# A change to a kernel

A Trainium2 kernel in raw Bass. Each change is traced through the code before it is run; then its result is given, and at the end why.

## The inputs

From the reference program:

~~~python
D_MODEL = 1024
BATCH = 1
SEQ = 256
DEPTH = 2
N_BRANCH = 4
ROPE_THETA = 500000.0
NORM_EPS = 1e-6
NEG_INF = -1e30
QBLOCK = 128
MAX_POS_OFFSET = 1024
A_GROUPS = 4
A_GROUP_DIM = 64
A_WIDTH = A_GROUPS * A_GROUP_DIM
A_CHUNK = 128
B_HEADS = 4
B_HEAD_DIM = 64
B_WIDTH = B_HEADS * B_HEAD_DIM
B_ROT_DIM = B_HEAD_DIM // 4
MOBA_BLOCK = 256
MOBA_TOPK = 3
MOBA_QCHUNK = 64
C_HEADS = 4
C_Q_RANK = 192
C_KV_RANK = 128
C_NOPE_DIM = 64
C_ROPE_DIM = 32
C_V_DIM = 64
C_QK_DIM = C_NOPE_DIM + C_ROPE_DIM
C_WIDTH = C_HEADS * C_V_DIM
D_WIDTH = 256
D_CONV = 31
FFN_DIM = 2816
N_EXPERTS = 8
TOP_K = 2
EXPERT_DIM = 1408
EXPERT_ROWS = 512
N_DENSE = (DEPTH + 1) // 2
N_MOE = DEPTH // 2
GATE_COLS = N_BRANCH * D_MODEL
A_COLS = 2 * A_WIDTH
B_COLS = 3 * B_WIDTH
C_COLS = C_Q_RANK + C_KV_RANK + C_ROPE_DIM
D_COLS = 2 * D_WIDTH
IN_COLS = GATE_COLS + A_COLS + B_COLS + C_COLS + D_COLS
kernel_name = 'hybrid_gated_gmlp_moba_mla_conv_moe_trunk'
~~~

The reference program's inputs, by name, type and shape:

~~~text
x: float32 [1, 256, 1024]
positions: int32 [1, 256]
attn_norm: float32 [2, 1024]
ffn_norm: float32 [2, 1024]
w_in: float32 [2, 1024, 6240]
a_ln_g: float32 [2, 256]
a_ln_b: float32 [2, 256]
a_ws: float32 [2, 4, 128, 128]
a_bs: float32 [2, 4, 128]
b_qn: float32 [2, 64]
b_kn: float32 [2, 64]
c_cq_norm: float32 [2, 192]
c_ckv_norm: float32 [2, 128]
c_w_uq: float32 [2, 192, 384]
c_w_ukv: float32 [2, 128, 512]
c_qn: float32 [2, 96]
c_kn: float32 [2, 96]
d_conv_w: float32 [2, 31, 256]
d_conv_b: float32 [2, 256]
d_ln_g: float32 [2, 256]
d_ln_b: float32 [2, 256]
w_branch: float32 [2, 4, 256, 1024]
w_out: float32 [2, 1024, 1024]
ffn_w_gate: float32 [1, 1024, 2816]
ffn_w_up: float32 [1, 1024, 2816]
ffn_w_down: float32 [1, 2816, 1024]
moe_router: float32 [1, 1024, 8]
moe_router_b: float32 [1, 8]
moe_w_gate: float32 [1, 8, 1024, 1408]
moe_w_up: float32 [1, 8, 1024, 1408]
moe_w_down: float32 [1, 8, 1408, 1024]
~~~

## The kernel

This version passes the check below. Parts that the changes do not touch are left out, as marked.

~~~python
from contextlib import ExitStack
import numpy as np
import concourse.bass as bass
from concourse import mybir
F32 = mybir.dt.float32
F32R = mybir.dt.float32r
I32 = mybir.dt.int32
U32 = mybir.dt.uint32
ALU = mybir.AluOpType
ACT = mybir.ActivationFunctionType
AX_X = mybir.AxisListType.X
P = 128
# ... lines 13 to 19 left out
HEADS = 4
# ... lines 21 to 39 left out
PIECE = 2048
HALF = PIECE // 2
RING = 3
ERING = 6
# ... lines 44 to 48 left out
MIX_PIECES = W0 + 4
PARTS = 6
FWIDTHS = [512] * (FFN // 512) + [FFN % 512]
FLAST = len(FWIDTHS) - 1
FDOWN = FFN // (2 * P)
FPIECES = sum(n // P for n in FWIDTHS) + FDOWN
FFN_BASE = MIX_PIECES
MOE_BASE = 2 * MIX_PIECES + FPIECES
ESTEPS = [512, 512, 384]
ES = len(ESTEPS)
PASS_PIECES = 18
# ... lines 60 to 63 left out
OFFSET = -MOE_BASE % RING
RANK0 = -1024.0
def ffn_piece(kind, i, part=0):
    first = FFN_BASE if i == 0 else FFN_BASE + 4 + 6 * (i - 1)
    parts = FWIDTHS[i] // 256 if kind != "d" else 0
    if kind == "d":
        if i == FLAST:
            return FFN_BASE + FPIECES - 1
        return FFN_BASE + 4 + 6 * i + 2 * (FWIDTHS[i + 1] // 256) + part
    return first + (parts if kind == "u" else 0) + part
def gate_piece(j):
    return GATE0 + 3 * j
def branch_piece(j):
    return GATE0 + 3 * j + 2
def piece_half(s):
    if s < GATE0:
        return 2 * CHUNKS[s // 2][1]
    return HALF // 2 if s < W0 and (s - GATE0) % 3 == 2 else HALF
def h_order(k):
    return [(m, g) for g in range(2) for m in range(MT)] if k == 0 else [(m, g) for m in range(MT) for g in range(2)]
def h_count(k, m, g):
    return 4 * k + h_order(k).index((m, g)) + 1
def h_bank(k, m, g):
    if k % 2 == 0:
        return 4 + m + 2 * g
    return m if g else 4 + m
def sum_bank(k, m, c):
    return 2 * m + c if k % 2 == 0 else 2 + 4 * m + c
ORDER = [(kind, 0, part) for kind in "gu" for part in range(2)]
for _s in range(1, ES):
    ORDER += [(kind, _s, part) for kind in "gu" for part in range(2)]
    ORDER += [("d", _s - 1, part) for part in range(2)]
ORDER += [("d", ES - 1, part) for part in range(2)]
def expert_half(j):
    kind, st, part = ORDER[j]
# ... lines 99 to 104 stand in the diff
          'moe_w_gate', 'moe_w_up', 'moe_w_down']
N_PARAM = 17
def build_trunk(nc, a, out):
    with ExitStack() as ctx:
        base = (nc.sbuf_base + 63) // 64 * 64
        top = [base]
        def place(name, shape, dt=F32):
            n = 4 * int(np.prod(shape[1:]))
            t = nc.alloc_sbuf_tensor_at(name, shape, dt, offset=top[0])
            top[0] += (n + 31) // 32 * 32
            return t
        x = place("x", [P, MT, D])
        h = place("h", [P, MT * D])
        hTh = place("hTh", [P, KD, T], F32R)
        hTl = place("hTl", [P, KD, T], F32R)
        oTh = place("oTh", [P, NB, 2, T], F32R)
        oTl = place("oTl", [P, NB, 2, T], F32R)
        ring = [place(f"ring{i}", [P, PIECE]) for i in range(RING)]
        whi = [place(f"whi{i}", [P, HALF], F32R) for i in range(PARTS)]
        wlo = [place(f"wlo{i}", [P, HALF], F32R) for i in range(PARTS)]
        ym = place("ym", [P, MT, D])
        gain = place("gain", [P, D])
        ident = place("ident", [P, P])
        tri384 = place("tri384", [P, 384])
        upper = place("upper", [P, P])
        ranker = place("ranker", [P, P], F32R)
        ones = place("ones", [P, P], F32R)
        mean_w = place("mean_w", [P, P])
        eps = place("eps", [P, 1])
        wr = place("wr", [P, KD, NE])
        rbias = place("rbias", [P, NE])
        wrp = place("wrp", [P, KD, 2 * NE], F32R)
        wrh, wrl = wrp[:, :, 0:NE], wrp[:, :, NE:2 * NE]
        fold = place("fold", [P, NE])
        tab = place("tab", [P, 4, PASSES])
# ... lines 140 to 182 left out
        ering = ring + [place(f"ring{i}", [P, PIECE]) for i in range(RING, ERING)]
# ... lines 184 to 211 left out
        tkeep = place("tkeep", [P, 2, MT])
        tweight = place("tweight", [P, 2, MT])
        trowi = place("trowi", [P, 2, MT], I32)
        rowmark = place("rowmark", [P, 1])
        prod = place("prod", [P, 3, 4, NE])
        prefix = place("prefix", [P, NE, NE])
        cnt = place("cnt", [P, NE])
        over = place("over", [P, NE])
        oidx = place("oidx", [P, NE])
        sel = place("sel", [P, 3, NE])
        eprod = place("eprod", [P, 3, NE])
        eidf = place("eidf", [P, PASSES])
        eidi = place("eidi", [P, PASSES], I32)
        lastf = place("lastf", [P, 3])
        lasti = place("lasti", [P, 2], I32)
        top[0] = max(end, top[0])
        print("mixer end", end, "moe end", top[0], "base", shared)
        assert top[0] <= nc.sbuf_usable_end, (top[0], nc.sbuf_usable_end)
        ystage = gain
        yrows = nc.dram_tensor("yrows", (PASSES * P, D), F32).ap()
        ypass = yrows.rearrange("(e p) d -> e p d", p=P)
        tokrow = [[t[:, m, :].bitcast(F32) for m in range(MT)] for t in (htokh, htokl)]
        hm = h[:, :].rearrange("p (m d) -> p m d", m=MT)
        scr0, scr1 = h[:, 0:D], h[:, D:2 * D]
        probs = h[:, 0:HEADS * 384].rearrange("p (h k) -> p h k", h=HEADS)
        cT = pT[:, 0:2, :].rearrange("p h k -> p (h k)").rearrange("p (c t) -> p c t", t=T)
        dsum, dsqsum, dsd = pT[:, 1, 0:T], pT[:, 2, 0:T], pT[:, 3, 0:T]
        yTh = oTh[:, :, :, :].rearrange("p n k t -> p (n k) t")
        yTl = oTl[:, :, :, :].rearrange("p n k t -> p (n k) t")
        ysq = ym[:, :, :].rearrange("p m d -> p (m d)")
        cn = scr1[:, 0:MT * 320].rearrange("p (m c) -> p m c", m=MT)
        kc = scr1[:, 0:MT * HEADS * C_QK].rearrange("p (m c) -> p m c", m=MT)
        bank = [ctx.enter_context(nc.psum_tensor(f"bank{i}", [P, 512], F32)) for i in range(8)]
        def sem(name):
            return ctx.enter_context(nc.semaphore(name))
# ... lines 247 to 253 stand in the diff
        gain0_in, gain_in, gain_free = sem("gain0_in"), sem("gain_in"), sem("gain_free")
        param_in = sem("param_in")
        layer_done = sem("layer_done")
        x_new = sem("x_new")
        rms_root, rstd_ready, h_ready = sem("rms_root"), sem("rstd_ready"), sem("h_ready")
        hT_mm, hT_hi, hT_lo = sem("hT_mm"), sem("hT_hi"), sem("hT_lo")
        prj_ev = sem("prj_ev")
        wprep_mm, wprep_ev = sem("wprep_mm"), sem("wprep_ev")
        ang_ready, trig_ready = sem("ang_ready"), sem("trig_ready")
        c_sq, cms, cms_root, cn_ready = sem("c_sq"), sem("cms"), sem("cms_root"), sem("cn_ready")
        cnT_mm, cnT_ev = sem("cnT_mm"), sem("cnT_ev")
        up_mm, up_ev = sem("up_mm"), sem("up_ev")
        qms, qms_root, cqk_ready = sem("qms"), sem("qms_root"), sem("cqk_ready")
        b_sq, bms, bms_root, bqk_ready = sem("b_sq"), sem("bms"), sem("bms_root"), sem("bqk_ready")
        qT_mm, qT_ev = sem("qT_mm"), sem("qT_ev")
        sc_mm, sc_ev, mx_ready, ex_done, pn_ready = (sem("sc_mm"), sem("sc_ev"), sem("mx_ready"), sem("ex_done"),
                                                     sem("pn_ready"))
        pT_mm, pT_ev = sem("pT_mm"), sem("pT_ev")
        o_mm = [sem(f"o_mm{n}") for n in range(NB)]
        o_hi = [sem(f"o_hi{n}") for n in range(NB)]
        o_lo = [sem(f"o_lo{n}") for n in range(NB)]
        glu_ready, zT_mm = sem("glu_ready"), sem("zT_mm")
        ams, ams_root, vln_ready = sem("ams"), sem("ams_root"), sem("vln_ready")
        az_mm, az_ev = sem("az_mm"), sem("az_ev")
        conv_ready, dmean_mm, dsq_ready, dvar_mm, dms_root = (
            sem("conv_ready"), sem("dmean_mm"), sem("dsq_ready"), sem("dvar_mm"), sem("dms_root"))
        dlin_ready, dsig_ready, do_ready = sem("dlin_ready"), sem("dsig_ready"), sem("do_ready")
        gate_sig = sem("gate_sig")
        br_ev = sem("br_ev")
        zpad_ready = sem("zpad_ready")
        tile_done = sem("tile_done")
        yT_mm, yT_hi, yT_lo = sem("yT_mm"), sem("yT_hi"), sem("yT_lo")
        sig_ready, act_ready = sem("sig_ready"), sem("act_ready")
        aT_mm, aT_hi, aT_lo = sem("aT_mm"), sem("aT_hi"), sem("aT_lo")
        router_in, tok_hi, tok_lo, wr_hi, wr_lo = (sem("router_in"), sem("tok_hi"), sem("tok_lo"), sem("wr_hi"),
                                                   sem("wr_lo"))
        ranker_ready = sem("ranker_ready")
        lg_mm, lgT_ev, lgT_mm, wtop_ready, member_ready, rank_mm, tab_ready = (
            sem("lg_mm"), sem("lgT_ev"), sem("lgT_mm"), sem("wtop_ready"), sem("member_ready"), sem("rank_mm"),
            sem("tab_ready"))
        rounds_ready = sem("rounds_ready")
        e_sig, e_act = sem("e_sig"), sem("e_act")
        wslot_ready, diff_ready = sem("wslot_ready"), sem("diff_ready")
        e_aT_mm, e_aT_hi, e_aT_lo = sem("e_aT_mm"), sem("e_aT_hi"), sem("e_aT_lo")
        pick_ready, rows_ready, pick_mm, pickT_ev = sem("pick_ready"), sem("rows_ready"), sem("pick_mm"), sem("pickT_ev")
        gat_mm, gat_hi, gat_lo = sem("gat_mm"), sem("gat_hi"), sem("gat_lo")
        y_mm, y_hi, y_lo = sem("y_mm"), sem("y_hi"), sem("y_lo")
        sca_mm, sca_add = sem("sca_mm"), sem("sca_add")
        y_out, fill_in, rows_landed, trow_ready = sem("y_out"), sem("fill_in"), sem("rows_landed"), sem("trow_ready")
        tokrow_in = [sem(f"tokrow_in{i}") for i in range(2 * MT)]
        class Piece:
            def __init__(self, first, i=0, per_round=0, experts=False):
                self.number = first + per_round * i
                self.first = first
                if experts:
                    j = first - MOE_BASE
                    self.slot = j % ERING
                    before = len([q for q in range(MOE_BASE) if (q + OFFSET) % RING == self.slot])
                    self.landed = 16 * (PASS_PIECES // ERING) * i + 16 * (before + j // ERING + 1)
                    self.raw = ering[self.slot]
                    self.depth = ERING
                else:
                    self.slot = (first + OFFSET) % RING
                    self.landed = (16 * (per_round // RING) * i
                                   + 16 * ((first - (self.slot - OFFSET) % RING) // RING + 1))
                    self.raw = ring[self.slot]
                    self.depth = RING
# ... lines 321 to 328 stand in the diff
        def split_lo(eng, pc, n=HALF, halves=(0, 1)):
            for hf in halves:
                eng.wait_ge(hi_done, 2 * pc.number + hf + 1)
                q = pc.part(hf)
                nc.vector.tensor_tensor(wlo[q][:, 0:n], pc.raw[:, hf * n:(hf + 1) * n],
                                        whi[q][:, 0:n].bitcast(F32), ALU.subtract).then_inc(lo_done, 1)
        def w_half(eng, pc, hf, n, cols):
            eng.wait_ge(lo_done, 2 * pc.number + hf + 1)
            q = pc.part(hf)
            return (whi[q][:, 0:n].rearrange("p (k c) -> p k c", c=cols),
                    wlo[q][:, 0:n].rearrange("p (k c) -> p k c", c=cols))
        def mm3(o, sh, sl, wh, wl, start, stop):
            nc.tensor.matmul(o, sh, wh, start=start, stop=False)
            nc.tensor.matmul(o, sh, wl, start=False, stop=False)
            return nc.tensor.matmul(o, sl, wh, start=False, stop=stop)
        def mixer_pieces(l):
            b = (MIX_PIECES + FPIECES) * l
            return [Piece(b + i) for i in range(MIX_PIECES)]
        def after_mixer(l, j):
            return Piece(FFN_BASE + j) if l == 0 else Piece(MOE_BASE + j, 0, PASS_PIECES, experts=True)
        n_chunk = len(CHUNKS)
        block = ctx.enter_context(nc.Block())
        @block.sync
        def _(sp):
            sp.dma_start(x[:, 0, :], a['x'][0, 0:P, :]).then_inc(x_in[0], 16)
# ... lines 354 to 363 stand in the diff
                for ci, (c0, n) in enumerate(CHUNKS):
                    for part in range(2):
                        fetch(pcs[2 * ci + part], w[:, 4 * part:4 * part + 4, GATES + c0:GATES + c0 + n], 4, n)
                for j in range(STEPS):
                    n, c = BRANCH_ORDER[j // 2], j % 2
                    g0 = D * n + 512 * c
                    for part in range(2):
                        fetch(pcs[gate_piece(j) + part], w[:, 4 * part:4 * part + 4, g0:g0 + 512], 4, 512)
                    wb = a['w_branch'][l, n].rearrange("(k p) n -> p k n", p=P)
                    fetch(pcs[branch_piece(j)], wb[:, :, 512 * c:512 * (c + 1)], 2, 512)
                wo = a['w_out'][l].rearrange("(k p) n -> p k n", p=P)
                for j in range(4):
                    fetch(pcs[W0 + j], wo[:, 2 * j:2 * j + 2, :], 2, D)
            wg = a['ffn_w_gate'][0].rearrange("(k p) n -> p k n", p=P)
            wu = a['ffn_w_up'][0].rearrange("(k p) n -> p k n", p=P)
            wd = a['ffn_w_down'][0].rearrange("(s k p) n -> s p k n", p=P, k=2)
            mixer_stream(0)
            for i, n in enumerate(FWIDTHS):
                for kind, w in (("g", wg), ("u", wu)):
                    for part in range(n // 256):
                        k = KD * 256 // n
                        fetch(Piece(ffn_piece(kind, i, part)), w[:, k * part:k * part + k, 512 * i:512 * i + n], k, n)
                if i:
                    for part in range(2):
                        fetch(Piece(ffn_piece("d", i - 1, part)), wd[2 * (i - 1) + part], 2, D)
            fetch(Piece(ffn_piece("d", FLAST)), wd[FDOWN - 1], 2, D)
            mixer_stream(1)
            eg = a['moe_w_gate'][0].rearrange("e (k p) n -> e p k n", p=P)
            eu = a['moe_w_up'][0].rearrange("e (k p) n -> e p k n", p=P)
            ed = a['moe_w_down'][0].rearrange("e (k p) n -> e p k n", p=P)
            def expert_stream(p, e):
                sp.wait_ge(lo_done, 2 * MOE_BASE)
                for j, (kind, st, part) in enumerate(ORDER):
                    n = ESTEPS[st]
                    pc = Piece(MOE_BASE + j, p, PASS_PIECES, experts=True)
                    if j == RING:
                        sp.wait_ge(layer_done, 2)
                    if kind == "d":
                        k0 = 512 // P * st + 2 * part
                        nk = n // P - 2 if part else 2
                        src = ed[bass.ds(e, 1), :, k0:k0 + nk, :].rearrange("e p k n -> (e p) k n")
                        fetch(pc, src, nk, D)
                    else:
                        w = eg if kind == "g" else eu
                        src = w[bass.ds(e, 1), :, 4 * part:4 * part + 4, 512 * st:512 * st + n]
                        fetch(pc, src.rearrange("e p k n -> (e p) k n"), 4, n)
            with sp.Fori(0, NE - 1) as p:
                expert_stream(p, p)
            sp.wait_ge(tab_ready, 1)
            last_pass = sp.value_load(lasti[0:1, 0:1], min_val=NE - 1, max_val=PASSES - 1)
            with sp.Fori(NE - 1, last_pass + 1) as p:
                e = sp.value_load(eidi[0:1, bass.ds(p, 1)], min_val=0, max_val=NE - 1)
                expert_stream(p, e)
            for c in range(2):
                for m in range(MT):
                    cols = slice(512 * c, 512 * (c + 1))
                    sp.wait_ge(sca_add, 2 * c + m + 1)
                    sp.dma_start(out[0, P * m:P * (m + 1), cols], x[:, m, cols]).then_inc(out_done, 16)
            sp.wait_ge(out_done, 64)
        @block.gpsimd
        def _(pool):
            pool.dma_start(posi[:, :], a['positions'][0].rearrange("(m p) -> p m", p=P),
                           allow_slow_non_contiguous=True).then_inc(pos_in, 16)
            def load_gain(k):
                pool.wait_ge(gain_free, 2 * k)
                src = a['attn_norm' if k % 2 == 0 else 'ffn_norm'][k // 2:k // 2 + 1, :]
                pool.dma_start(gain[:, :], src.to_broadcast([P, D])).then_inc(gain_in, 16)
            def row(dst, src, slow=False):
                pool.dma_start(dst, src, allow_slow_non_contiguous=slow).then_inc(param_in, 16)
            def load_params(l):
                def vec(name):
                    return a[name][l:l + 1, :]
                for i, w in enumerate('qk'):
                    row(bgain[:, i, :], vec(f'b_{w}n').to_broadcast([P, HD]))
                    row(cqkgain[:, i, :], vec(f'c_{w}n').to_broadcast([P, C_QK]))
                row(cngain[:, 0:CQ], vec('c_cq_norm').to_broadcast([P, CQ]))
                row(cngain[:, CQ:CQ + CKV], vec('c_ckv_norm').to_broadcast([P, CKV]))
                row(again[:, 0, :], vec('a_ln_g').to_broadcast([P, BW]))
                row(again[:, 1, :], vec('a_ln_b').to_broadcast([P, BW]))
                row(wsr[:, :, :], a['a_ws'][l].rearrange("g t s -> t g s"))
                row(abs_[:, :], a['a_bs'][l].rearrange("g t -> t g"), slow=True)
                row(uq[:, 0, :], a['c_w_uq'][l, 0:P, :])
                row(uq[0:CQ - P, 1, :], a['c_w_uq'][l, P:CQ, :])
                row(ukv[:, :], a['c_w_ukv'][l])
                row(cwr[0:D_CONV, :], a['d_conv_w'][l])
                for i, name in enumerate(('d_conv_b', 'd_ln_g', 'd_ln_b')):
                    row(dcol[:, i, :], a[name][l].rearrange("(c p) -> p c", p=P), slow=True)
            nc.gpsimd.memset(ident[:, :], 0.0).then_inc(pool_seq, 1)
            nc.gpsimd.memset(tri384[:, :], 0.0).then_inc(pool_seq, 1)
            nc.gpsimd.memset(upper[:, :], 1.0).then_inc(pool_seq, 1)
            nc.gpsimd.memset(ones[:, :].bitcast(F32), 1.0)
            nc.gpsimd.memset(fold[:, :], 0.0)
            nc.gpsimd.memset(mean_w[:, :], 1.0 / BW)
            nc.gpsimd.memset(eps[:, :], EPS)
            for i in range(16):
                nc.gpsimd.memset(inv[:, i:i + 1], float(np.float32(THETA) ** np.float32(-2.0 * i / 32)))
            pool.wait_ge(pool_seq, 3)
            nc.gpsimd.affine_select(out=ident[:, :], in_=ident[:, :], compare_op=ALU.not_equal, fill=1.0, base=0,
                                    pattern=[[-1, P]], channel_multiplier=1)
            for c in (0, 256):
                nc.gpsimd.affine_select(out=tri384[:, c:c + P], in_=tri384[:, c:c + P], compare_op=ALU.is_ge,
# ... lines 465 to 471 stand in the diff
            pool.wait_ge(pool_seq, 4)
            nc.gpsimd.affine_select(out=fold[:, :], in_=fold[:, :], compare_op=ALU.not_equal, fill=1.0, base=0,
                                    pattern=[[-1, NE]], channel_multiplier=1).then_inc(pool_seq, 1)
            pool.wait_ge(pool_seq, 5)
            nc.gpsimd.affine_select(out=fold[:, :], in_=fold[:, :], compare_op=ALU.not_equal, fill=1.0, base=-NE,
                                    pattern=[[-1, NE]], channel_multiplier=1)
            nc.gpsimd.affine_select(out=before_e[:, :, :], in_=before_e[:, :, :], compare_op=ALU.is_gt, fill=0.0,
# ... lines 479 to 485 stand in the diff
            load_gain(2)
            load_gain(3)
            for e in range(NE - 1, PASSES):
                pool.dma_start(ypass[e].rearrange("p (k c) -> p k c", c=P),
                               ones[:, :].bitcast(F32).unsqueeze(1).to_broadcast([P, D // P, P])).then_inc(fill_in, 16)
            pool.wait_ge(fill_in, 16 * (PASSES - NE + 1))
            pool.wait_ge(trow_ready, 1)
            pool.wait_ge(rows_landed, 1)
            for c in range(2):
                for m in range(MT):
                    pool.indirect_dma_start(tokrow[c][m], None, yrows,
                                            bass.IndirectOffsetOnAxis(ap=trowi[:, c, m:m + 1], axis=0)
                                            ).then_inc(tokrow_in[MT * c + m], 16)
        @block.tensor
        def _(pe):
            def idle_products(n):
                for _ in range(n):
                    nc.tensor.matmul(bank[3][:, 0:P], ident[:, :], upper[:, :], start=True, stop=True)
            def transposed_h(k, groups=None):
                for m, g in groups or h_order(k):
                    pe.wait_ge(h_ready, h_count(k, m, g))
                    for j in range(4):
                        last = nc.tensor.transpose(bank[h_bank(k, m, g)][:, P * j:P * (j + 1)],
                                                   hm[:, m, P * (4 * g + j):P * (4 * g + j + 1)], ident[:, :])
                    last.then_inc(hT_mm, 1)
            def prep(l):
                pe.wait_ge(param_in, 16 * N_PARAM * (l + 1))
                pe.wait_ge(hT_lo, 8 * l + 4)
                for g in range(4):
                    nc.tensor.transpose(bank[7][:, P * g:P * (g + 1)], wsr[:, g, :], ident[:, :])
                for c in range(2):
                    last = nc.tensor.transpose(bank[6][:, 32 * c:32 * c + D_CONV], cwr[0:D_CONV, P * c:P * (c + 1)],
                                               ident[0:D_CONV, 0:D_CONV])
                last.then_inc(wprep_mm, 1)
            def c_latent_T(l):
# ... lines 521 to 528 left out
            def c_up(l):
                pe.wait_ge(cnT_ev, l + 1)
                pe.wait_ge(wprep_ev, l + 1)
                for m in range(MT):
                    t = slice(P * m, P * (m + 1))
# ... lines 534 to 538 left out
            def c_qkT(l):
                pe.wait_ge(cqk_ready, l + 1)
                pe.wait_ge(az_ev, l + 1)
                for w, src in enumerate((ctq, kc)):
                    if w:
                        pe.wait_ge(o_lo[0], l + 1)
                    for hd in range(HEADS):
                        for m in range(MT):
                            b = bank[4 + 2 * w + hd // 2]
                            o = T * (hd % 2) + P * m
                            last = nc.tensor.transpose(b[0:C_QK, o:o + P], src[:, m, C_QK * hd:C_QK * (hd + 1)],
# ... lines 550 to 623 left out
            def d_mean(l, src, ready, done, b):
                pe.wait_ge(ready, l + 1)
                nc.tensor.matmul(bank[b][:, 0:T], mean_w[:, :], src, start=True, stop=True).then_inc(done, 1)
            def by_tokens(pc, hn, n, per_half, out_bank, norm, part):
                w = []
                for m in range(MT):
                    pe.wait_ge(hT_lo, 4 * norm + 2 * m + part + 1)
                    t = slice(P * m, P * (m + 1))
# ... lines 632 to 642 left out
            def tile_by_tile(pc, k, tokens, norm):
                w = [w_half(pe, pc, hf, HALF, D) for hf in range(2)]
                for m in range(MT):
                    for c in range(2):
                        for hf in range(2):
                            sh, sl = tokens(m, hf)
                            o = slice(512 * c, 512 * (c + 1))
# ... lines 650 to 657 left out
            def mixer(l):
                pcs = mixer_pieces(l)
                def columns(s, part, n, b):
                    for hf in range(2):
                        wh, wl = w_half(pe, pcs[s], hf, 2 * n, n)
                        for i in range(2):
                            k = 4 * part + 2 * hf + i
                            for m in range(MT):
                                t = slice(P * m, P * (m + 1))
# ... lines 667 to 669 left out
                def branch(j):
# ... lines 671 to 677 left out
                    for k in range(2):
                        wh, wl = w_half(pe, pcs[branch_piece(j)], k, 512, 512)
                        for m in range(MT):
                            t = slice(P * m, P * (m + 1))
# ... lines 682 to 693 left out
                def out_piece(j):
# ... lines 695 to 699 left out
                    for hf in range(2):
                        wh, wl = w_half(pe, pcs[W0 + j], hf, HALF, D)
                        k = 2 * j + hf
                        for m in range(MT):
                            t = slice(P * m, P * (m + 1))
# ... lines 705 to 771 left out
            def ffn():
                def gate_up(kind, i, b):
                    n = FWIDTHS[i]
                    kk = HALF // n
                    for part in range(n // 256):
                        pc = Piece(ffn_piece(kind, i, part))
                        if kind == "g" and i == 0:
                            by_tokens(pc, HALF, n, kk, b, 1, part)
                            continue
                        for hf in range(2):
                            wh, wl = w_half(pe, pc, hf, HALF, n)
                            for j in range(kk):
                                k = 2 * kk * part + kk * hf + j
                                for m in range(MT):
                                    t = slice(P * m, P * (m + 1))
# ... lines 787 to 798 left out
                def down(i, part):
                    pe.wait_ge(aT_lo, 2 * i + part + 1)
                    pc = Piece(ffn_piece("d", i, part))
                    for hf in range(2):
                        wh, wl = w_half(pe, pc, hf, HALF, D)
                        f = 2 * part + hf
                        for m in range(MT):
                            t = slice(P * m, P * (m + 1))
# ... lines 807 to 825 left out
                tile_by_tile(Piece(ffn_piece("d", FLAST)), 0, lambda m, hf: (aTh[a][:, hf, P * m:P * (m + 1)],
# ... lines 827 to 873 left out
            def gather(q, part, b):
                if part == 0:
                    pe.wait_ge(pick_ready, q + 1)
                for k in (2 * part, 2 * part + 1):
                    o = bank[b][:, T * (k % 2):T * (k % 2) + T]
                    for m in range(MT):
                        c = slice(P * k, P * (k + 1))
# ... lines 881 to 904 left out
            def expert_pass(p, q, side, before=None, more=True):
                first = before is None
# ... lines 907 to 917 left out
                def down_part(pc, st, part):
                    if part == 0:
                        pe.wait_ge(e_aT_lo, ES * p + st + 1)
                        if st == 0 and not first:
# ... lines 922 to 925 left out
                    for hf in range(2):
                        wh, wl = w_half(pe, pc, hf, HALF // 2 if one else HALF, 512)
                        for c in range(1 if one else 2):
                            k, cc = (2, hf) if one else (2 * part + hf, c)
                            t = slice(P * k, P * (k + 1))
# ... lines 931 to 933 left out
                def last_down():
# ... lines 935 to 937 left out
                    for c in range(2):
                        for k in range(3):
                            pc = Piece(MOE_BASE + PASS_PIECES - 2 + k // 2, p, PASS_PIECES, experts=True)
                            hf = c if k == 2 else k
                            wh, wl = w_half(pe, pc, hf, HALF // 2 if k == 2 else HALF, 512)
                            t = slice(P * k, P * (k + 1))
# ... lines 944 to 952 left out
                for j, (kind, st, part) in enumerate(ORDER):
                    pc = Piece(MOE_BASE + j, p, PASS_PIECES, experts=True)
# ... lines 955 to 968 left out
                    if kind == "g" and part == 0:
# ... lines 970 to 973 left out
                        elif not first:
# ... lines 975 to 1004 left out
        def _(act_e):
# ... lines 1006 to 1012 left out
            def norm_upper(k, first, n):
                for m, g in h_order(k)[first:first + n]:
# ... lines 1015 to 1017 left out
            def token_norm(k, piece=None):
                if k == 0:
                    norm_upper(k, 0, 2)
                    split_hi(act_e, Piece(0), piece_half(0))
                    norm_upper(k, 2, 2)
                    split_hi(act_e, Piece(1), piece_half(1))
                    link(square_sum(k, 0))
                else:
                    act_e.wait_ge(x_new, 4 * (k - 1) + 2)
                    square_sum(k, 0)
                    for i in range(4):
                        if i == 3:
                            split_hi(act_e, piece, piece_half(1) if k == 2 else HALF)
# ... lines 1031 to 1067 left out
            def mixer(l):
                pcs = mixer_pieces(l)
                def chunk_ev(ci):
                    c0, n = CHUNKS[ci]
                    act_e.wait_ge(w_used, 2 * pcs[2 * ci + 1].number + 2)
# ... lines 1073 to 1103 left out
                def gate_ev(j):
                    act_e.wait_ge(w_used, 2 * pcs[gate_piece(j) + 1].number + 2)
# ... lines 1106 to 1115 left out
                for s in range(MIX_PIECES):
                    if s + 2 < MIX_PIECES:
                        split_hi(act_e, pcs[s + 2], piece_half(s + 2))
                    elif s + 2 == MIX_PIECES:
# ... lines 1120 to 1202 left out
            def ffn():
                def silu(i, b):
                    act_e.wait_ge(w_used, 2 * Piece(ffn_piece("g", i, FWIDTHS[i] // 256 - 1)).number + 2)
# ... lines 1206 to 1217 left out
                for n in range(FPIECES - 1):
                    q = FFN_BASE + n
                    split_hi(act_e, Piece(q + 2), HALF if n + 2 < FPIECES else piece_half(0))
# ... lines 1221 to 1227 left out
            def expert_pass(p, q, side, before=None, more=True):
                first = before is None
                def pc(j):
                    return Piece(MOE_BASE + j, p, PASS_PIECES, experts=True)
# ... lines 1232 to 1235 left out
                if not first:
# ... lines 1237 to 1239 left out
                for j, (kind, st, part) in enumerate(ORDER):
                    if first and j == 0:
                        split_hi(act_e, pc(2), expert_half(2), (1,))
                    elif j + 2 < PASS_PIECES:
                        split_hi(act_e, pc(j + 2), expert_half(j + 2))
# ... lines 1245 to 1247 left out
                    if kind == "g" and part:
                        n = ESTEPS[st]
                        act_e.wait_ge(w_used, 2 * pc(j).number + 2)
# ... lines 1251 to 1263 left out
                if not first and more:
                    act_e.wait_ge(y_out, 16 * before + 16)
            def rows_out(q):
                act_e.wait_ge(w_used, 2 * (MOE_BASE + PASS_PIECES) + 2 * PASS_PIECES * q)
# ... lines 1268 to 1293 left out
            token_norm(2, Piece(FFN_BASE + FPIECES + 1))
# ... lines 1295 to 1302 left out
            split_hi(act_e, after_mixer(1, 2), HALF, (0,))
# ... lines 1304 to 1315 left out
        def _(dve):
# ... lines 1317 to 1322 left out
            def lower_hT(k, groups):
                for m, g in groups:
                    dve.wait_ge(hT_hi, h_count(k, m, g))
                    o = slice(P * m, P * (m + 1))
# ... lines 1327 to 1329 left out
            def token_norm(k, last_piece=None, stage=0, piece=None):
                if k == 0:
                    dve.wait_ge(gain0_in, 16)
                    for m, c in h_order(0):
                        dve.wait_ge(x_in[m], 16)
                        cols = slice(512 * c, 512 * (c + 1))
                        V.tensor_tensor(hm[:, m, cols], x[:, m, cols], gain[:, cols], ALU.mult).then_inc(h_ready, 1)
                else:
                    dve.wait_ge(gain_in, 16 * k)
                    for m in range(MT):
                        for c in range(2):
                            if m == 0 or c == 0:
                                dve.wait_ge(tile_done, 3 * stage - 2 + 2 * m + c)
                            else:
                                dve.wait_ge(w_used, 2 * last_piece.number + 2)
                            cols = slice(512 * c, 512 * (c + 1))
                            o = x[:, m, cols]
                            V.tensor_tensor(o, o, bank[sum_bank(k, m, c)][:, :], ALU.add).then_inc(x_new, 1)
                            dve.wait_ge(x_new, 4 * (k - 1) + 2 * m + c + 1)
                            V.tensor_tensor(hm[:, m, cols], o, gain[:, cols], ALU.mult).then_inc(h_ready, 1)
# ... lines 1350 to 1352 left out
                if k == 0:
                    lower_hT(k, [(0, 0), (1, 0)])
                    split_lo(dve, Piece(0), piece_half(0))
                    lower_hT(k, [(0, 1), (1, 1)])
                    split_lo(dve, Piece(1), piece_half(1))
                elif k == 3:
                    lower_hT(k, [(0, 0), (1, 0), (0, 1), (1, 1)])
                else:
                    lower_hT(k, [(0, 1), (1, 0)])
                    split_lo(dve, piece, piece_half(1) if k == 2 else HALF)
# ... lines 1363 to 1421 left out
            def c_sum_qk(l):
                dve.wait_ge(up_ev, l + 1)
                for w in range(2):
                    sq = ysq[:, 768 * w:768 * (w + 1)].rearrange("p (m h c) -> p m h c", m=MT, h=HEADS)
                    dst = stat[:, 20 + 8 * w:28 + 8 * w].rearrange("p (m h) -> p m h", m=MT)
                    last = V.tensor_reduce(dst, sq, AX_X, ALU.add)
                last.then_inc(qms, 1)
            def c_scale_qk(l):
# ... lines 1430 to 1433 left out
                for w, src in enumerate((q4, k4)):
                    rs = stat[:, 20 + 8 * w:28 + 8 * w].rearrange("p (m h) -> p m h", m=MT)
                    V.tensor_tensor(src, src, rs.unsqueeze(3).to_broadcast([P, MT, HEADS, C_QK]), ALU.mult)
                link(V.engine_nop())
            def c_rotate_qk(l):
# ... lines 1439 to 1442 left out
                for w, src in enumerate((ctq[:, :, :], kc)):
                    src = src.rearrange("p m (h c) -> p (m h) c", h=HEADS)
                    last = V.tensor_tensor(src, src, cqkgain[:, w, :].unsqueeze(1).to_broadcast([P, MT * HEADS, C_QK]),
                                           ALU.mult)
                link(last)
                for src in (q4, k4):
                    rope(src[:, :, :, HD:HD + 16], src[:, :, :, HD + 16:C_QK], 1, scr0, HEADS, 16)
# ... lines 1450 to 1455 left out
            def b_rotate_qk(l):
# ... lines 1457 to 1462 left out
                for m in range(MT):
                    src = qk[:, m, :].rearrange("p (w h c) -> p w h c", w=2, h=HEADS)
                    last = V.tensor_tensor(src, src, bgain[:, :, :].unsqueeze(2).to_broadcast([P, 2, HEADS, HD]),
# ... lines 1466 to 1523 left out
            def conv_taps(l, first, n):
                if first == 0:
                    dve.wait_ge(zpad_ready, l + 1)
                    dve.wait_ge(wprep_ev, l + 1)
                for i in range(first, first + n):
# ... lines 1529 to 1539 left out
                if first + n == 2 * D_CONV:
# ... lines 1541 to 1546 left out
                link(V.tensor_tensor(zpad[:, :, 0:T], dxc[:, :, :], dxc[:, :, :], ALU.mult))
                V.tensor_tensor(dsqsum, zpad[:, 0, 0:T], zpad[:, 1, 0:T], ALU.add).then_inc(dsq_ready, 1)
            def d_finish(l):
                dve.wait_ge(dms_root, l + 1)
                link(V.reciprocal(dsd, dsd))
                link(V.tensor_tensor(dxc[:, :, :], dxc[:, :, :], dsd.unsqueeze(1).to_broadcast([P, 2, T]), ALU.mult))
                for c in range(2):
                    last = V.tensor_scalar(dxc[:, c, :], dxc[:, c, :], dcol[:, 1, c:c + 1], dcol[:, 2, c:c + 1],
                                           ALU.mult, ALU.add)
                last.then_inc(dlin_ready, 1)
            def d_gate(l):
                dve.wait_ge(dsig_ready, l + 1)
                V.tensor_tensor(dacc[:, :, :], dxc[:, :, :], zpad[:, :, 0:T], ALU.mult).then_inc(do_ready, 1)
            def merge(l, j, pc):
                i, c = j // 2, j % 2
                dve.wait_ge(gate_sig, 2 * STEPS * l + 2 * j + 2)
                dve.wait_ge(w_used, 2 * pc.number + 2)
                for m in range(MT):
                    y = ym[:, m, 512 * c:512 * (c + 1)]
                    g = gsig[:, j % 2, m, :]
                    if i == 0:
                        V.tensor_tensor(y, g, bank[m][:, :], ALU.mult).then_inc(br_ev, 1)
                    else:
                        V.tensor_tensor(g, g, bank[m][:, :], ALU.mult).then_inc(dve_seq, 1)
                        own[0] += 1
                if i:
                    for m in range(MT):
                        y = ym[:, m, 512 * c:512 * (c + 1)]
                        dve.wait_ge(dve_seq, own[0] + m + 1 - MT)
                        V.tensor_tensor(y, y, gsig[:, j % 2, m, :], ALU.add).then_inc(br_ev, 1)
            def merged_lower(l, g):
                for m in range(MT):
                    dve.wait_ge(yT_hi, 4 * l + 2 * g + m + 1)
                    o = slice(P * m, P * (m + 1))
                    V.tensor_tensor(yTl[:, 4 * g:4 * g + 4, o], bank[4 + m][:, :].rearrange("p (k t) -> p k t", t=P),
                                    yTh[:, 4 * g:4 * g + 4, o].bitcast(F32), ALU.subtract).then_inc(yT_lo, 1)
# ... lines 1583 to 1590 stand in the diff
                    if s == 9:
                        c_rotate_qk(l)
                        o_lower(l, 0, 6)
                    if s + 2 < MIX_PIECES:
                        split_lo(dve, pcs[s + 2], piece_half(s + 2))
                    elif s + 2 == MIX_PIECES:
                        split_lo(dve, after_mixer(l, 0))
                    if s == 3:
                        prep(l)
                    if s == 4:
                        c_norm_latents(l)
                    if s == 6:
                        a_norm(l)
                    if s == 7:
                        c_sum_qk(l)
                        a_gate(l)
                    if s == 8:
                        c_scale_qk(l)
                    if s == 10:
                        b_sum_qk(l)
                        b_rotate_qk(l)
                    if s == 11:
                        softmax_start(l, 0)
                    if s == 13:
                        softmax_end(l, 0, 0)
                    if s == 14:
                        softmax_end(l, 0, 1)
                    if s == 16:
                        o_lower(l, 1, 4)
                    if s == 17:
                        softmax_start(l, 1)
                    if s == 19:
                        softmax_end(l, 1, 0)
                    if s == 20:
                        softmax_end(l, 1, 1)
                    if s == 21:
# ... lines 1627 to 1631 left out
                    if s in taps:
                        conv_taps(l, *taps[s])
# ... lines 1634 to 1646 left out
            def ffn():
                def gated(i, b):
                    n = FWIDTHS[i]
                    for m in range(MT):
                        dve.wait_ge(sig_ready, 2 * i + m + 1)
                        if m == 0:
                            dve.wait_ge(w_used, 2 * Piece(ffn_piece("u", i, n // 256 - 1)).number + 2)
# ... lines 1654 to 1657 left out
                def turned(i, b):
                    for g in range(FWIDTHS[i] // 256):
                        dve.wait_ge(aT_hi, 2 * i + g + 1)
                        o = slice(2 * g, 2 * g + 2)
# ... lines 1662 to 1664 left out
                for n in range(FPIECES - 1):
                    q = FFN_BASE + n
                    split_lo(dve, Piece(q + 2), HALF if n + 2 < FPIECES else piece_half(0))
# ... lines 1668 to 1719 left out
            def token_lower(m, half):
                dve.wait_ge(tok_hi, m + 1)
                c = slice(512 * half, 512 * (half + 1))
# ... lines 1723 to 1794 left out
            def expert_pass(p, q, side, before=None, more=True):
                first = before is None
                def pc(j):
                    return Piece(MOE_BASE + j, p, PASS_PIECES, experts=True)
# ... lines 1799 to 1803 left out
                def product(j, st):
                    n = ESTEPS[st]
                    dve.wait_ge(w_used, 2 * pc(j).number + 2)
                    dve.wait_ge(e_sig, ES * p + st + 1)
                    V.tensor_tensor(eact[:, 0:n], esig[:, 0:n], bank[3][:, 0:n], ALU.mult).then_inc(e_act, 1)
                if not first:
# ... lines 1810 to 1813 left out
                for j, (kind, st, part) in enumerate(ORDER):
# ... lines 1815 to 1819 left out
                    if last_turn:
                        split_lo(dve, pc(j + 2), expert_half(j + 2), (0,))
                        turned(st + 1)
                        split_lo(dve, pc(j + 2), expert_half(j + 2), (1,))
                    elif j + 2 < PASS_PIECES:
                        split_lo(dve, pc(j + 2), expert_half(j + 2))
# ... lines 1826 to 1835 left out
                    if kind == "d" and part and st == 0 and first:
# ... lines 1837 to 1846 left out
                    if kind == "d" and part == 0 and st == 1 and first:
# ... lines 1848 to 1882 left out
            token_norm(1, Piece(MIX_PIECES - 1), 1, after_mixer(0, 1))
            router_prep()
            ffn()
            token_norm(2, Piece(FFN_BASE + FPIECES - 1), 2, Piece(FFN_BASE + FPIECES + 1))
# ... lines 1887 to 1920 left out
~~~

## The check

Each version is built for the chip and then run in the instruction-level simulator with its race detector on. The run must end, and the outputs must be finite and agree with the reference within bounds. A version can fail by a data race, a semaphore race, a deadlock, NaN or inf, wrong values, a read of memory that it has not written, or a refusal by the build. The simulator fills memory that was never written with NaN and refuses most reads of bytes that still belong to an earlier tile.

## Change 1, to the kernel above

~~~diff
--- before.py
+++ after.py
@@ -99,6 +99,14 @@
     if kind != "d":
         return 2 * ESTEPS[st]
     return (ESTEPS[st] // P - 2) * D // 2 if part else D
+def raw_half(s):
+    if s < MIX_PIECES:
+        return piece_half(s)
+    if s < MIX_PIECES + FPIECES:
+        return HALF
+    if s < MOE_BASE:
+        return piece_half(s - MIX_PIECES - FPIECES)
+    return expert_half(s - MOE_BASE)
 INPUTS = ['x', 'positions', 'attn_norm', 'ffn_norm', 'w_in', 'a_ln_g', 'a_ln_b', 'a_ws', 'a_bs', 'b_qn', 'b_kn',
           'c_cq_norm', 'c_ckv_norm', 'c_w_uq', 'c_w_ukv', 'c_qn', 'c_kn', 'd_conv_w', 'd_conv_b', 'd_ln_g',
           'd_ln_b', 'w_branch', 'w_out', 'ffn_w_gate', 'ffn_w_up', 'ffn_w_down', 'moe_router', 'moe_router_b',
@@ -247,7 +255,7 @@
         x_in = [sem(f"x_in{m}") for m in range(MT)]
         pos_in, iota_ready = sem("pos_in"), sem("iota_ready")
         out_done = sem("out_done")
-        raw_in = [sem(f"raw_in{i}") for i in range(ERING)]
+        raw_in = [[sem(f"raw_in{i}_{hf}") for hf in range(2)] for i in range(ERING)]
         hi_done, lo_done, w_used = sem("hi_done"), sem("lo_done"), sem("w_used")
         const_ready = sem("const_ready")
         pool_seq, dve_seq, act_seq = sem("pool_seq"), sem("dve_seq"), sem("act_seq")
@@ -321,8 +329,8 @@
             def part(self, hf):
                 return (2 * self.first + hf) % PARTS
         def split_hi(eng, pc, n=HALF, halves=(0, 1)):
-            eng.wait_ge(raw_in[pc.slot], pc.landed)
             for hf in halves:
+                eng.wait_ge(raw_in[pc.slot][hf], pc.landed)
                 if pc.first >= PARTS // 2:
                     eng.wait_ge(w_used, 2 * pc.number + hf + 1 - PARTS)
                 nc.scalar.copy(whi[pc.part(hf)][:, 0:n], pc.raw[:, hf * n:(hf + 1) * n]).then_inc(hi_done, 1)
@@ -354,10 +362,16 @@
             sp.dma_start(gain[:, :], a['attn_norm'][0:1, :].to_broadcast([P, D])).then_inc(gain0_in, 16)
             sp.dma_start(x[:, 1, :], a['x'][0, P:2 * P, :]).then_inc(x_in[1], 16)
             def fetch(pc, src, k, cols):
-                if pc.first >= pc.depth:
-                    sp.wait_ge(lo_done, 2 * pc.number - 2 * pc.depth + 2)
                 dst = pc.raw[:, 0:k * cols].rearrange("p (k c) -> p k c", c=cols)
-                sp.dma_start(dst, src).then_inc(raw_in[pc.slot], 16)
+                for hf in range(2):
+                    if pc.first >= pc.depth:
+                        whole = hf or k * cols // 2 > raw_half(pc.first - pc.depth + (PASS_PIECES if MOE_BASE <= pc.first < MOE_BASE + ERING else 0))
+                        sp.wait_ge(lo_done, 2 * pc.number - 2 * pc.depth + (2 if whole else 1))
+                    if k == 1:
+                        part = (slice(0, P), slice(0, 1), slice(cols // 2 * hf, cols // 2 * (hf + 1)))
+                    else:
+                        part = (slice(0, P), slice(k // 2 * hf, k // 2 * (hf + 1)), slice(0, cols))
+                    sp.dma_start(dst[part], src[part]).then_inc(raw_in[pc.slot][hf], 16)
             def mixer_stream(l):
                 pcs = mixer_pieces(l)
                 w = a['w_in'][l].rearrange("(k p) n -> p k n", p=P)
@@ -465,7 +479,7 @@
                                         fill=NEG, base=0, pattern=[[-1, P]], channel_multiplier=1)
             nc.gpsimd.affine_select(out=upper[:, :], in_=upper[:, :], compare_op=ALU.is_ge, fill=0.0, base=0,
                                     pattern=[[1, P]], channel_multiplier=-1).then_inc(const_ready, 1)
-            pool.wait_ge(raw_in[Piece(0).slot], Piece(0).landed)
+            pool.wait_ge(raw_in[Piece(0).slot][1], Piece(0).landed)
             load_params(0)
             nc.gpsimd.iota(iotai[:, :], pattern=[[1, P]], base=0, channel_multiplier=0)
             nc.gpsimd.memset(before_e[:, :, :], 1.0).then_inc(pool_seq, 1)
@@ -479,7 +493,7 @@
                                     base=0, pattern=[[1, NE], [-1, NE]], channel_multiplier=0).then_inc(iota_ready, 1)
             pool.dma_start(wr[:, :, :], a['moe_router'][0].rearrange("(k p) e -> p k e", p=P)).then_inc(router_in, 16)
             pool.dma_start(rbias[:, :], a['moe_router_b'][0:1, :].to_broadcast([P, NE])).then_inc(router_in, 16)
-            pool.wait_ge(raw_in[Piece(9).slot], Piece(9).landed)
+            pool.wait_ge(raw_in[Piece(9).slot][1], Piece(9).landed)
             load_gain(1)
             pool.wait_ge(layer_done, 1)
             load_params(1)
@@ -1583,8 +1597,8 @@
             def mixer(l):
                 pcs = mixer_pieces(l)
                 merges = {12: 0, 15: 1, 18: 2, 21: 3, 24: 4, 27: 5, 30: 6, 33: 7}
-                taps = {4: (0, 4), 5: (4, 10), 6: (14, 12), 13: (26, 4), 14: (30, 4), 16: (34, 8), 20: (42, 4),
-                        22: (46, 8), 23: (54, 8)}
+                taps = {4: (0, 4), 5: (4, 6), 6: (10, 6), 13: (16, 4), 14: (20, 4), 15: (24, 6), 16: (30, 8),
+                        20: (38, 8), 22: (46, 8), 23: (54, 8)}
                 for s in range(MIX_PIECES):
                     if s == 2:
                         glu(l)
~~~

### Trace

1. The hunks in order.
 - `raw_half(s)` is added: elements per half for any piece index.
 - `raw_in` becomes 6 x 2 semaphores.
 - `split_hi` waits `raw_in[pc.slot][hf]` inside its half loop.
 - `fetch` issues two DMAs per piece, each behind its own `lo_done` wait and incrementing its own semaphore.
 - Two gpsimd waits name `[1]` of slots of pieces 0 and 9.
 - `taps` in the DVE mixer is repartitioned, with a new entry at s = 15.

2. Semaphore space. The printed declarations come to about 140 and six are added, under the Trainium skill's 256 per core. No SBUF is added.

3. Does each DMA half cover exactly the bytes that `split_hi` half hf reads, `pc.raw[:, hf*n:(hf+1)*n]`?
 - Chunk pieces: k = 4, cols = n, half = 2n; `piece_half` gives `2 * CHUNKS[s // 2][1]`.
 - Gate: 2 x 512 = 1024 = `HALF`. Branch: k = 2, cols 512, half 512 = `HALF // 2`. `w_out`: 1 x 1024.
 - FFN: width 512 has k = 4, half 1024; the last width is 2816 % 512 = 256 with k = 8, half 4 x 256 = 1024. Down: 1024.
 - Expert gate/up: halves 1024, 1024, 768, and `expert_half` returns 2 x 384 = 768 for the last. Expert down part 1 of step 2: nk = 3 - 2 = 1, so the `k == 1` branch cuts columns 0:512 and 512:1024; `expert_half` is 1 x 1024 // 2 = 512.
 All agree. For a (P, k, cols) destination laid out k-major, the row cut at k//2 is also the flat cut. The slices of `src` have the same shapes as those of `dst`; on the dynamic expert source only static dimensions are cut, after the rearrange to three dimensions.

4. Count on each semaphore. Every occupancy of a slot adds 16 to `[slot][0]` and 16 to `[slot][1]`, so `landed` holds for each separately. Piece 0: slot `OFFSET`, landed 16. Piece 3: landed 32 on the same slot. Expert j = 6, pass 0: slot 0, one occupancy after j = 0, as the formula `before + j // ERING + 1` says; each further pass adds 18/6 = 3 occupancies, 48.

5. Can two DMAs share a semaphore in flight, the hazard that the Trainium skill's DMA page describes (early increments of a later DMA filling an earlier count)? For half 0 of piece N+3 SP waits at least `lo_done >= 2N+1`. That increment belongs to the lower subtraction of N half 0, which waited `hi_done`, which followed ACT's wait for the full 16 on `[slot][0]`. Half 1 waits 2N+2 and likewise follows `[slot][1]`. One DMA per semaphore is outstanding, so this closes.

6. Overwrite of the raw bytes by the early half 0. With the wait at 2N+1, the old piece's half 1 may still be unread. Is the new half 0 inside old half 0? `whole` is true whenever `k * cols // 2 > raw_half(old)`.
 - Old branch piece (512), new half 1024: whole, wait 2N+2.
 - Old gate (1024), new branch half 512: the early wait suffices, as 0:512 lies in 0:1024.
 - Old expert j = 17 (half 512), new j = 5 of the next pass: kind is "g" or "u" or "d" with half at least 512; if 1024 > 512, whole.
 - Old j with half 768, new 1024: whole.
 ACT's read of the old half precedes the DVE's, through `hi_done`. Half 1 always waits for both old halves, so it may write anywhere in the slot. New half 1 starting inside old half 0 is covered too.

7. Is the index given to `raw_half` the true last occupant?
 - Ring pieces: first - 3. For the first piece of FFN, MIX_PIECES - 3 goes to `piece_half`; for the second mixer the index minus MIX_PIECES + FPIECES lands in 0..MIX_PIECES - 1.
 - Experts j >= 6: first - 6, the same slot in the same pass.
 - Experts j = 0..5 in pass p >= 1: MOE_BASE + j - 6 + 18 = MOE_BASE + 12 + j, the last six of the previous pass; the counted wait 2(number - 6) + 1 names that same piece.
 - Pass 0, j = 0..2: the true occupant is MOE_BASE - 3 + j, while the counted wait names MOE_BASE - 6 + j. Does this expose ring bytes? `sp.wait_ge(lo_done, 2 * MOE_BASE)` stands at the head of `expert_stream`, so every ring piece has been split.
 - Pass 0, j = 3..5: these slots overlay other buffers; `sp.wait_ge(layer_done, 2)` at `j == RING` is before either half is issued.

8. Does an odd `lo_done` value mean half 0? `split_lo` runs `halves` in order and waits `hi_done` 2N + hf + 1, with all printed increments on the DVE alone. The split `(0,)`, `turned`, `(1,)` keeps the order. The Trainium skill states that the VectorE queue is strict FIFO, and the increments ride on the instructions themselves. So 2N+1 is half 0 of N.

9. `split_hi` with partial halves: `split_hi(act_e, after_mixer(1, 2), HALF, (0,))` waits only `[slot][0]`; later `split_hi(act_e, pc(2), ..., (1,))` waits `[slot][1]`. Each half that is copied has its own wait, so no half is read unlanded.

10. Deadlock. SP's half-0 wait is no stronger than the former wait and its half-1 wait is the former one. Consumers no longer wait for half 1 before half 0. No new edge points backwards, and half 0 followed by half 1 is the order the consumers use.

11. The gpsimd waits on `[1]` of piece 0 and piece 9: counts are reached when half 1 lands; they only pace later loads. `load_gain` still has `gain_free`. No data dependence rested on the first half there.

12. The taps. Old: 4, 10, 12, 4, 4, 8, 4, 8, 8 = 62 = 2 x 31. New ranges: 0-4, 4-10, 10-16, 16-20, 20-24, 24-30, 30-38, 38-46, 46-54, 54-62. They are contiguous in s order 4, 5, 6, 13, 14, 15, 16, 20, 22, 23, cover 62 once, start on even indices as before, and end at s = 23 as before. `first == 0` and `first + n == 2 * D_CONV` each trigger once, at the same s. The loop body's inner lines are left out; the printed lines show only its start waits and the condition of its end action, neither of which this repartition changes. `zpad` is rewritten in the squaring after the last tap, so the later position of middle taps does not outlive their source. At s = 15 a merge also runs on the same DVE queue; it touches `ym`, `gsig` and banks, and its `dve_seq` wait is relative to `own[0]`, so it tolerates neighbours.

13. Weighing. The riskiest new access is the half-0 DMA issued while the old half 1 is still being read; `whole` with `raw_half` confines it to old half 0, and the head wait `2 * MOE_BASE` closes the one place where the counted piece is not the occupant. Residual doubt lies in the unprinted tap body and in the doubled dynamic DMAs of the loops. The forecast is a pass.

Verdict before the run: it passes the check (chance of passing: 87 in 100).

### Result

The version passed the check. It also gave the right result on a Trainium2 chip.

## Why change 1 passed

A near version failed with a data race:

~~~text
RaceCondition: Single-core race (core 0)
WRITE(ring1_56) without proper synchronization with prior op READ(ring1_56) which is DVE instruction #27, but this WRITE is only synchronized with DVE instructions through #26. The current op is SDMA packets on HWDGE queue of SP (qSPDynamicHW) engines 0,1,2,3,4,5,6,7,8,9,10,11,12,13,14,15 (#13 on engine 0).
Prior Instruction I-8605 : DVE TensorTensor wait:S[hi_done]>=6 out=[dt.float32r@wlo5_69_set:[[1024, 128], [1, 704]]] in=[dt.float32@ring1_56_set+704:[[2048, 128], [1, 704]], dt.float32@whi5_63_set:[[1024, 128], [1, 704]]] op=AluOpType.subtract  update:S[lo_done]++1
[cut]
~~~

From that version to this one:

~~~diff
--- before.py
+++ after.py
@@ -100,4 +100,12 @@
         return 2 * ESTEPS[st]
     return (ESTEPS[st] // P - 2) * D // 2 if part else D
+def raw_half(s):
+    if s < MIX_PIECES:
+        return piece_half(s)
+    if s < MIX_PIECES + FPIECES:
+        return HALF
+    if s < MOE_BASE:
+        return piece_half(s - MIX_PIECES - FPIECES)
+    return expert_half(s - MOE_BASE)
 INPUTS = ['x', 'positions', 'attn_norm', 'ffn_norm', 'w_in', 'a_ln_g', 'a_ln_b', 'a_ws', 'a_bs', 'b_qn', 'b_kn',
           'c_cq_norm', 'c_ckv_norm', 'c_w_uq', 'c_w_ukv', 'c_qn', 'c_kn', 'd_conv_w', 'd_conv_b', 'd_ln_g',
@@ -358,5 +366,6 @@
                 for hf in range(2):
                     if pc.first >= pc.depth:
-                        sp.wait_ge(lo_done, 2 * pc.number - 2 * pc.depth + 1 + hf)
+                        whole = hf or k * cols // 2 > raw_half(pc.first - pc.depth + (PASS_PIECES if MOE_BASE <= pc.first < MOE_BASE + ERING else 0))
+                        sp.wait_ge(lo_done, 2 * pc.number - 2 * pc.depth + (2 if whole else 1))
                     if k == 1:
                         part = (slice(0, P), slice(0, 1), slice(cols // 2 * hf, cols // 2 * (hf + 1)))
@@ -1589,6 +1598,6 @@
                 pcs = mixer_pieces(l)
                 merges = {12: 0, 15: 1, 18: 2, 21: 3, 24: 4, 27: 5, 30: 6, 33: 7}
-                taps = {4: (0, 4), 5: (4, 10), 6: (14, 12), 13: (26, 4), 14: (30, 4), 16: (34, 8), 20: (42, 4),
-                        22: (46, 8), 23: (54, 8)}
+                taps = {4: (0, 4), 5: (4, 6), 6: (10, 6), 13: (16, 4), 14: (20, 4), 15: (24, 6), 16: (30, 8),
+                        20: (38, 8), 22: (46, 8), 23: (54, 8)}
                 for s in range(MIX_PIECES):
                     if s == 2:
~~~

An early half-0 wait is sound only if the new half lies inside the old half 0. The code decides this, and the near version's message shows the cost of ignoring it.

Instruction I-8605 waits `S[hi_done]>=6`, so it is half 1 of piece 2, reading `ring1` elements 704 to 1407; its `lo_done` increment makes the count 6. The next piece in that slot is piece 5. In the near version its half-0 fetch waited `2 * pc.number - 2 * pc.depth + 1 + hf`, that is 10 - 6 + 1 = 5, which only covers piece 2's half 0. The message agrees: synchronised through DVE #26, while the read is #27. The half-1 fetch waited 6, so the racing write is half 0, and it must be longer than 704; `CHUNKS` is not printed, so its exact length is not known.

Here `k * cols // 2 > raw_half(2)`, with `raw_half(2)` = `piece_half(2)` = 704, makes `whole` true and the wait 6. Where a new half fits inside the old half 0, the wait stays at the old half 0's odd count, and the half-0 write leaves the old half 1's bytes untouched. At the expert start, `sp.wait_ge(lo_done, 2 * MOE_BASE)` and `sp.wait_ge(layer_done, 2)` cover the slots whose occupant the count does not name. The near version on a chip: not run.

The trace in hindsight. The forecast was right, and step 6 decided it: it named the overwrite of the old half 1 and the `whole` test, though it did not try the unequal chunk widths where the near version broke.
Step 6, "Old gate (1024), new branch half 512", never arises: the period is 3 and `RING` is 3, so a branch follows a branch, the first one a chunk.
Step 12, "its `dve_seq` wait is relative to `own[0]`": at s = 15 the merge is j = 1, i = 0, which has no `dve_seq` wait.
Step 13, "the one place": step 7 lists two, j = 0..2 and j = 3..5.
Steps 7 and 12 leaned partly on left-out overlay and tap lines; the pass settles those doubts, and the one about doubled loop DMAs.

To carry over. When a slot's refill is split into halves with separate release waits and successive occupants have different half sizes, compare each new half's extent with the previous occupant's halves, not just the semaphore counts.
